# A change to a kernel

A Trainium2 kernel in Tile. Each change is traced through the code before it is run; then its result is given, and at the end why.

## The inputs

From the reference program:

~~~python
D_MODEL = 1024
BATCH = 1
SEQ = 1024
DEPTH = 1
N_MEM = 256
D_MIX = D_MODEL
POOL_WIDTH = D_MIX // 2
POOL_WINDOWS = (2, 4, 8, 16)
POOL_GROUPS = len(POOL_WINDOWS)
POOL_GROUP_DIM = POOL_WIDTH // POOL_GROUPS
SGU_WIDTH = D_MIX - POOL_WIDTH
SGU_HEADS = 4
SGU_HEAD_DIM = SGU_WIDTH // SGU_HEADS
CHUNK = 128
D_IN_PROJ = POOL_WIDTH + 2 * SGU_WIDTH
XATTN_HEADS = 4
XATTN_HEAD_DIM = D_MODEL // XATTN_HEADS
D_FF = 2816
CONV_WIDTH = 3
EPS = 1e-6
kernel_name = "hybrid_pool_sgu_memxattn_convffn"
_drawn_inputs = setup_inputs
def setup_inputs(seed: int = 0) -> dict:
    key = jax.random.key(seed)
    ks = jax.random.split(key, 24)
    f32 = jnp.float32
    n = lambda k, shape, s: (jax.random.normal(k, shape, f32) * s)
    gain = lambda k, shape: 1.0 + 0.05 * jax.random.normal(k, shape, f32)
    L = DEPTH
    return {
        "x": jax.random.normal(ks[0], (BATCH, SEQ, D_MODEL), f32),
        "mem": jax.random.normal(ks[1], (BATCH, N_MEM, D_MODEL), f32),
        "norm_mix_g": gain(ks[2], (L, D_MODEL)),
        "w_in": n(ks[3], (L, D_MODEL, D_IN_PROJ), D_MODEL ** -0.5),
        "pool_w": n(ks[4], (L, POOL_GROUPS, POOL_GROUP_DIM, POOL_GROUP_DIM), POOL_GROUP_DIM ** -0.5),
        "pool_scale": 1.0 + 0.1 * jax.random.normal(ks[5], (L, POOL_WIDTH), f32),
        "sgu_g": gain(ks[6], (L, SGU_WIDTH)),
        "sgu_w": n(ks[7], (L, SGU_HEADS, CHUNK, CHUNK), CHUNK ** -0.5),
        "sgu_b": 1.0 + 0.05 * jax.random.normal(ks[8], (L, SGU_HEADS, CHUNK), f32),
        "w_out": n(ks[9], (L, D_MIX, D_MODEL), D_MIX ** -0.5),
        "norm_xattn_g": gain(ks[10], (L, D_MODEL)),
        "mem_norm_g": gain(ks[11], (L, D_MODEL)),
        "wq": n(ks[12], (L, D_MODEL, D_MODEL), D_MODEL ** -0.5),
        "wk": n(ks[13], (L, D_MODEL, D_MODEL), D_MODEL ** -0.5),
        "wv": n(ks[14], (L, D_MODEL, D_MODEL), D_MODEL ** -0.5),
        "wo": n(ks[15], (L, D_MODEL, D_MODEL), D_MODEL ** -0.5),
        "norm_ffn_g": gain(ks[16], (L, D_MODEL)),
        "w_up": n(ks[17], (L, D_MODEL, 2 * D_FF), D_MODEL ** -0.5),
        "conv_w": n(ks[18], (L, CONV_WIDTH, 2 * D_FF), CONV_WIDTH ** -0.5),
        "conv_b": n(ks[19], (L, 2 * D_FF), 0.02),
        "w_down": n(ks[20], (L, D_FF, D_MODEL), D_FF ** -0.5),
        "final_norm_g": gain(ks[21], (D_MODEL,)),
    }
def setup_inputs(seed=0):
    import zlib
    import numpy as np
    out = dict(_drawn_inputs(seed))
    spreads = {}
    factors = {'sgu_g': 4.086,
     'sgu_b': 3.144,
     'norm_xattn_g': 8.0,
     'mem_norm_g': 8.0,
     'conv_b': 27.457,
     'norm_ffn_g': 8.0}
    for name, (base, spread) in spreads.items():
        noise = np.random.default_rng([zlib.crc32(name.encode()), seed]).standard_normal(out[name].shape)
        drawn = base * np.exp(spread * noise) if base else spread * noise
        out[name] = __import__('jax').numpy.asarray(drawn.astype(out[name].dtype))
    for name, factor in factors.items():
        out[name] = (out[name] * factor).astype(out[name].dtype)
    return out
~~~

## The kernel

This version passes the check below. Parts that the changes do not touch are left out, as marked.

~~~python
from contextlib import ExitStack
import concourse.bass as bass
import concourse.tile as tile
from concourse import mybir
from concourse.masks import make_identity
from concourse._compat import with_exitstack
F32 = mybir.dt.float32
F32R = mybir.dt.float32r
AF = mybir.ActivationFunctionType
ALU = mybir.AluOpType
AX = mybir.AxisListType
ET = mybir.EngineType
P = 128
D = 1024
S = 1024
M = 256
NT = S // P
KT = D // P
DFF = 2816
NF = DFF // P
EPS = 1e-6
WINDOWS = (2, 4, 8, 16)
NPAR = 8 * 4 + 4 + 4 + 44 * 4
@with_exitstack
def kernel_body(ctx: ExitStack, tc: tile.TileContext, a, out: bass.AP):
    nc = tc.nc
    pool = ctx.enter_context(tc.tile_pool(name="sb", bufs=1))
    ps_attn = ExitStack()
    psum = ps_attn.enter_context(
        tc.tile_pool(name="ps", bufs=2, space=bass.MemoryType.PSUM, reuse_waits="tile")
    )
    dram = ctx.enter_context(tc.tile_pool(name="dram", bufs=1, space=bass.MemoryType.DRAM))
    ctx.enter_context(tc.manual_schedule(engines={ET.PE, ET.SP}))
    slot = {}
    hslot = {}
    res = [pool.tile([P, D], F32, name=f"res{i}") for i in range(NT)]
    rawb = [pool.tile([P, 1024], F32, name=f"raw{i}") for i in range(2)]
    wb = [pool.tile([P, 1024], F32R, name=f"wb{i}") for i in range(4)]
    tb = [None] * 4
    def renew(i, dt):
        slot[i] = pool.tile([P, 2048], dt, tag=f"slot{i}", name=f"slot{i}")
    def renew_half(i, h, dt):
        hslot[i, h] = pool.tile([P, 1024], dt, tag=f"h{i}_{h}", name=f"h{i}_{h}")
    def renew_temp(i, dt):
        tb[i] = pool.tile([P, 1024], dt, tag=f"tb{i}", name=f"tb{i}")
    def renew_misc(dt):
        return pool.tile([P, 1024], dt, tag="misc", name="misc")
    def half(i, h):
        if i in slot:
            return slot[i][:, h * 1024 : (h + 1) * 1024]
        return hslot[i, h]
    def quarter(s, k):
        return half(s, k % 4 // 2)[:, k % 2 * 512 : k % 2 * 512 + 512]
    for i in range(16):
        if i == 7 or i > 11:
            for h in range(2):
                renew_half(i, h, F32R if i == 7 else F32)
        else:
            renew(i, F32R)
    for i in range(4):
        renew_temp(i, F32)
    misc = renew_misc(F32R)
    ident = pool.tile([P, P], F32, name="ident")
    ones = pool.tile([P, P], F32, name="ones")
    par = pool.tile([P, NPAR], F32, name="par")
    small = pool.tile([P, 192], F32, name="small")
    keep = pool.tile([P, 32], F32, name="keep")
    mhalf = pool.tile([P, 1], F32, name="mhalf")
    inv = pool.tile([P, 16], F32, name="inv")
    def f32(ap):
        return ap.bitcast(F32)
    def big():
        return psum.tile([P, 1024], F32, tag="big", name="big")
    def sm():
        return psum.tile([P, 512], F32, tag="sm", name="sm", bufs=4)
# ... lines 76 to 80 left out
    def tiny(n=1):
        if nsmall[0] + n > 192:
            nsmall[0] = 0
        i = nsmall[0]
        nsmall[0] += n
        return small[:, i : i + n]
    raws = [list(rawb)]
    nraw = [0]
    def raw():
        r = raws[0][nraw[0] % len(raws[0])]
        nraw[0] += 1
        return r
    nw = [0]
    def wpair():
        i = nw[0] % 2
        nw[0] += 1
        return wb[2 * i], wb[2 * i + 1]
    nt = [0]
    trange = [[0, 1, 2, 3]]
    def temp():
        t = tb[trange[0][nt[0] % len(trange[0])]]
        nt[0] += 1
        return t
    def mm(o, l, r, start, stop, more=False):
        i = nc.tensor.matmul(o, l, r, start=start, stop=stop, skip_group_check=more)
    def mm3(o, lh, ll, rh, rl, start, stop, more=False):
        mm(o, lh, rh, start, False, more)
        mm(o, lh, rl, False, False, more)
        mm(o, ll, rh, False, stop, more)
    def transpose(o, i_):
        i = nc.tensor.transpose(o, i_, ident)
    copied = [None]
    def split(src, hi, lo, scale=None):
        if scale is None:
            copied[0] = nc.scalar.copy(hi, src)
            nc.vector.tensor_tensor(lo, src, f32(hi), ALU.subtract)
        else:
            nc.scalar.activation(hi, src, AF.Copy, scale=scale)
            nc.vector.scalar_tensor_tensor(lo, src, scale, f32(hi), ALU.mult, ALU.subtract)
    def load(dst, src):
        nc.sync.dma_start(dst, src)
    def rstd_row(src, r, junk=None):
        ss, v = tiny(), tiny()
        nc.scalar.activation(temp() if junk is None else junk, src, AF.Square, accum_out=ss)
        nc.vector.tensor_scalar(v, ss, 1.0 / D, EPS, ALU.mult, ALU.add)
        nc.gpsimd.tensor_tensor(r, v, mhalf, ALU.pow)
        return r
    def stream(src_ap, k, parts=1):
        r = raw()
        load(r.rearrange("p (k n) -> p k n", k=k), src_ap)
        hi, lo = wpair()
        with tc.high_priority():
            for q in range(parts):
                c = slice(q * 1024 // parts, (q + 1) * 1024 // parts)
                split(r[:, c], hi[:, c], lo[:, c])
        return (hi.rearrange("p (k n) -> p k n", k=k), lo.rearrange("p (k n) -> p k n", k=k))
    nc.vector.memset(mhalf, -0.5)
# ... lines 138 to 145 left out
    def xT(t, k):
        v = lambda s: quarter(s, k)
        return v(4 * t + k // 4), v(4 * t + 2 + k // 4)
    vw = lambda k: tuple(slot[s + k // 4].rearrange("p (k n) -> p k n", k=4)[:, k % 4] for s in (8, 10))
    raws[0] = [half(s, h) for s in (12, 13, 14, 15) for h in (0, 1)] + list(rawb)
    def xload(t, kp):
        r = raw().rearrange("p (k n) -> p k n", k=2)
        load(r, a["xT"][t, kp])
        return r
    def xsplit(t, kp, r):
        for j in range(2):
            k = 2 * kp + j
            hi, lo = xT(t, k)
            split(r[:, j], hi, lo, pg1[:, k : k + 1])
    rx, rv = [], []
    for kp in range(4):
        r, q = (raw().rearrange("p (k n) -> p k n", k=2) for _ in range(2))
        for j in (0, 1) if kp < 2 else (slice(0, 2),):
# ... lines 164 to 166 left out
            load(q[:, j], a["w_v"][kp][:, j])
        rx.append(r)
        rv.append(q)
    load(par[:, 24:NPAR], a["params"][:, 24:NPAR])
    for i in range(4):
        load(res[i], a["x"][i])
    rxb = [xload(1, 0), xload(1, 1)]
    for kp in range(4):
        for j in range(2):
            k = 2 * kp + j
            split(rx[kp][:, j], *xT(0, k), pg1[:, k : k + 1])
            split(rv[kp][:, j], *vw(k))
    rxb += [xload(1, 2), xload(1, 3)]
    for i in range(4, 8):
# ... lines 181 to 184 left out
    for k in range(KT):
        wh, wl = vw(k)
        xh, xl = xT(0, k)
        for t in range(4):
            c = slice(t * P, (t + 1) * P)
            mm3(vps[t], xh[:, c], xl[:, c], wh, wl, k == 0, k == KT - 1)
    rstd1 = [rstd_row(res[i], keep[:, i : i + 1]) for i in range(4)]
    for kp in range(4):
# ... lines 193 to 195 left out
    def v_norm(i, ps):
        nc.scalar.activation(vn[i], ps, AF.Gelu, scale=rstd1[i])
        st, mv, vr, rs = tiny(6), tiny(2), tiny(), tiny()
        nc.vector.bn_stats(st, vn[i])
        nc.vector.bn_aggr(mv, st)
        nc.vector.tensor_scalar(vr, mv[:, 1:2], EPS, None, ALU.add)
        nc.gpsimd.tensor_tensor(rs, vr, mhalf, ALU.pow)
        nc.vector.tensor_scalar(vn[i], vn[i], mv[:, 0:1], rs, ALU.subtract, ALU.mult)
    for i in range(4):
        v_norm(i, vps[i])
    sgw = half(14, 0)[:, 0:512].rearrange("p (h t) -> p h t", h=4)
    sgb = half(14, 0)[:, 512:1024]
    load(sgw, a["sgu_w"])
    load(sgb, a["sgu_b"].broadcast_to([P, 512]))
# ... lines 210 to 212 left out
    for i in range(4, 8, 2):
        b = big()
        for j in range(2):
            c = slice((i + j - 4) * P, (i + j - 3) * P)
            for k in range(KT):
                xh, xl = xT(1, k)
                mm3(b[:, j * 512 : (j + 1) * 512], xh[:, c], xl[:, c], *vw(k), k == 0, k == KT - 1)
        for j in range(2):
            v_norm(i + j, b[:, j * 512 : (j + 1) * 512])
    wf = [[[dram.tile([P, 1024], F32, tag=f"wf{k}_{cc}_{x}", name=f"wf{k}_{cc}_{x}") for x in range(2)]
           for cc in range(2)] for k in range(7)]
    nform = [0]
    def form_load(cc):
        for j in range(2):
            for n in range(2):
                load(res[2 * j + n].rearrange("p (k n) -> p k n", k=2), a["w_out"][n, 2 + cc if j == 0 else cc])
    def make_form(f, s, hi, lo):
# ... lines 230 to 237 left out
        elif s == 6:
            minus(f22, f22, f12)
        split((f11, f12, f12, f21, f21, f22, f22)[s], hi, lo)
        return (0, 1, 2, 5, 3, 6, 4)[s]
    def form(cc, s):
        o = 4 + 2 * (nform[0] % 2)
        nform[0] += 1
        hi, lo = (res[o + x].bitcast(F32R) for x in range(2))
        return wf[make_form(res[:4], s, hi, lo)][cc], hi, lo
    def form_store(place, hi, lo):
        nc.sync.dma_start(place[0], f32(hi))
        nc.sync.dma_start(place[1], f32(lo))
    pu_raw = []
    def pu_load(m):
        if m < 8:
            r = raw()
            load(r.rearrange("p (k n) -> p k n", k=8), a["w_pu"][m])
            pu_raw.append(r)
    def in_proj(m):
        pu_load(m + 1)
        r = pu_raw[m]
        hi, lo = wpair()
        with tc.high_priority():
            for q in range(2):
                c = slice(q * 512, (q + 1) * 512)
                split(r[:, c], hi[:, c], lo[:, c])
        wh, wl = (x.rearrange("p (k n) -> p k n", k=8) for x in (hi, lo))
        b = big()
        for t in range(2):
            for k in range(KT):
                xh, xl = xT(t, k)
                mm3(b[:, t * 512 : (t + 1) * 512], wh[:, k], wl[:, k], xh, xl, k == 0, k == KT - 1)
        return b
    for i in range(8, 12):
        renew(i, F32)
    Ay = lambda j, cc: slot[8 + 2 * j + cc].rearrange("p (c n) -> p c n", c=2)
    plan = [(cc, s) for cc in (1, 0) for s in range(7)]
    made = []
    def form_steps(n):
        for _ in range(n):
            if len(made) == 2 or (made and not plan):
                form_store(*made.pop(0))
            if plan:
                if plan[0][1] == 0:
                    form_load(plan[0][0])
                made.append(form(*plan.pop(0)))
    plw = misc.rearrange("p (s g d) -> p s g d", s=2, g=4)
    pl = half(15, 0)[:, :512]
    load(pl, a["pool_w"])
    split(pl, misc[:, :512], misc[:, 512:])
    pu_load(0)
    trange[0] = [1, 2, 3]
# ... lines 290 to 321 left out
    for i in (14, 15):
        for h in range(2):
            renew_half(i, h, F32R)
    def window(g, b):
        win = WINDOWS[g]
        p = tb[1]
        nc.vector.tensor_tensor(p, b, R, ALU.mult)
        src, w, n = p, 1, 0
        bufs = [half(12, g % 2), half(13, g % 2)]
        while w < win:
            dst = bufs[n % 2]
# ... lines 333 to 338 left out
        nc.vector.scalar_tensor_tensor(src[:, e:], src[:, e:], 1.0 / win, p[:, e:], ALU.mult, ALU.subtract)
        split(src, tb[2], tb[3])
    def pool_out(g):
        b = big()
        for t in range(2):
            c = slice(t * 512, (t + 1) * 512)
            mm3(b[:, c], plw[:, 0, g], plw[:, 1, g], tb[2][:, c], tb[3][:, c], True, True)
        nc.scalar.activation(Ay(1, g // 2)[:, g % 2], b, AF.Copy, scale=pps[:, g : g + 1])
# ... lines 347 to 356 left out
    def add_res(i, n, ps):
        r = res[i][:, n * 512 : (n + 1) * 512]
        nc.vector.tensor_tensor(r, r, ps, ALU.add)
    four = lambda x: x.rearrange("p (c n) -> p c n", c=2)
    halves = lambda i: [half(i, h) for h in range(2)]
    class Seven:
        outs = ([(0, 0)], [(1, 1)], [(1, 0)], [(1, 0)], [(1, 1)], [(0, 0)], [(0, 1)])
        def __init__(self, part, forms, order, a_set, b_set, last=(5, 6)):
            self.part, self.forms, self.a_set, self.b_set = part, forms, a_set, b_set
            self.steps = [(k, cc) for k in (0, 1, 2, 3, 4, *last) for cc in order]
            self.in_val = (1, 3, 5) if last[0] == 5 else (1, 3)
            self.ops = {}
            self.bank = self.val = None
        def operands(self, d):
            if d >= 14:
                return
            k, cc = self.steps[d]
            B = self.b_set(d)
            for x in range(2):
                load(f32(B[x]), self.forms[k][cc][x])
            A = self.a_set(d)
            j, t = ((0, 0), (0, 1), (0, 1), (1, 1), (0, 0), (1, 0), (0, 1))[k]
            split(self.part(j, t, cc), four(A[0]), four(A[1]))
            self.ops[d] = [four(x) for x in (*A, *B)]
        def sums(self, d):
# ... lines 382 to 393 left out
        def evict(self, k, i):
            for t, n in self.outs[k]:
                add_res(4 * t + i, n, (self.val if k in self.in_val else self.bank)[i])
        def multiply(self, d, rows=range(4)):
            k, cc = self.steps[d]
            ah, al, bh, bl = self.ops[d]
            fresh = k in (0, 1, 5)
            for i in rows:
                cols = slice(i * P, (i + 1) * P)
                o = (self.val if k in self.in_val else self.bank)[i]
                for c in range(2):
                    first, last = d % 2 == 0 and c == 0, d % 2 == 1 and c == 1
                    mm3(o, ah[:, c, cols], al[:, c, cols], bh[:, c], bl[:, c], fresh and first, last, not fresh)
        def evict_step(self, d):
            if d >= 2:
                for i in (0, 1) if d % 2 == 0 else (2, 3):
                    self.evict(self.steps[d][0] - 1, i)
    def wide():
        v = [big(), big()]
        return [v[i // 2][:, i % 2 * 512 : i % 2 * 512 + 512] for i in range(4)]
# ... lines 414 to 433 left out
    def mem_split(q, r):
        for j in range(4):
            k = 4 * q + j
            split(r[:, j], memT[0][:, k], memT[1][:, k], pgm[:, k : k + 1])
    mem_diag = []
    def mem_row():
        b = big()
        for q in range(2):
            mm(b[:, q * P : (q + 1) * P], ones, mem_diag[q], True, True)
        nc.vector.tensor_copy(Rm, b[:, :256])
    rstd2 = {}
    def token_rstd(i):
        rstd2[i] = rstd_row(res[i], keep[:, 16 + i : 17 + i])
    mem_raw = []
    mem_first = []
    for d in range(14):
# ... lines 450 to 461 left out
        if d == 5:
            nc.vector.tensor_scalar(pg2s, pg2, 1.0 / 16, None, ALU.mult)
            for q in range(2):
                mem_raw.append(raw().rearrange("p (k m) -> p k m", k=4))
                load(mem_raw[q], a["memT"][:, 4 * q : 4 * q + 4])
        if d in (7, 8):
            mem_split(d - 7, mem_raw[d - 7])
            mem_raw.append(raw())
            load(mem_raw[-1], a["mem"][d - 7])
        if d in (9, 10):
# ... lines 472 to 477 left out
        if d in (11, 12):
            mem_first.append(stream(a["wk"][d - 11], 8))
        if d == 11:
            for q in range(2):
                mem_diag.append(misc[:, 256 + q * P : 256 + (q + 1) * P])
                nc.vector.tensor_scalar(mem_diag[q], ident, keep[:, 8 + q : 9 + q], None, ALU.mult)
        if d in (12, 13):
# ... lines 485 to 492 left out
    for i in range(8, 12):
        renew(i, F32R)
    for i in (12, 13):
        for h in range(2):
            renew_half(i, h, F32R)
    def mem_proj(w, dst):
        for q in range(4):
# ... lines 500 to 511 left out
            t = t.rearrange("p (j m) -> p j m", j=2)
            split(t, dst[0][:, 2 * q : 2 * q + 2], dst[1][:, 2 * q : 2 * q + 2])
    mem_proj(a["wk"], kT)
    mem_proj(a["wv"], vT)
    bf = [[dram.tile([P, 1024], F32, tag=f"bf{j}_{n}", name=f"bf{j}_{n}") for n in range(2)] for j in range(2)]
    wfa = [[[dram.tile([P, 1024], F32, tag=f"wfa{k}_{cc}_{x}", name=f"wfa{k}_{cc}_{x}") for x in range(2)]
            for cc in range(2)] for k in range(7)]
    renew(6, F32)
    for h in range(2):
        renew_half(7, h, F32)
    heads = [(n, h) for h in (1, 3, 0, 2) for n in range(2)]
    wo_raw = []
    def wo_load():
        if len(wo_raw) < len(heads):
            n, h = heads[len(wo_raw)]
            wo_raw.append(raw())
            load(wo_raw[-1].rearrange("p (k n) -> p k n", k=2), a["wo"][n, h])
    for _ in range(3):
        wo_load()
    def B_head(i):
# ... lines 532 to 534 left out
        with tc.high_priority():
            split(wo_raw[i], hi, lo)
        wh, wl = (w.rearrange("p (k n) -> p k n", k=2) for w in (hi, lo))
        f = half(6 + h // 2, n)
        for mt in range(2):
            b = sm()
# ... lines 541 to 549 left out
    def form_a(cc, s):
        quarters = [half(6 + j, n) for j in range(2) for n in range(2)]
        if (cc, s) == (1, 0):
            for q in range(4):
                load(quarters[q], bf[q // 2][q % 2])
        hi, lo = halves(4 + nform[0] % 2)
        nform[0] += 1
        return wfa[make_form(quarters, s, hi, lo)][cc], hi, lo
    def form_steps_a(n):
        for _ in range(n):
            if len(made) == 2 or (made and not plan_a):
                form_store(*made.pop(0))
            if plan_a:
                made.append(form_a(*plan_a.pop(0)))
    def turn(src, hi, lo):
        for q in range(2):
            b = sm()
            for j in range(4):
                k = 4 * q + j
                transpose(b[:, j * P : (j + 1) * P], src[:, k * P : (k + 1) * P])
            b = b.rearrange("p (k t) -> p k t", k=4)
            split(b, hi[:, 4 * q : 4 * q + 4], lo[:, 4 * q : 4 * q + 4])
    x2 = {}
    def x2_turn(i):
        t = temp()
        nc.vector.tensor_scalar(t, res[i], rstd2[i], None, ALU.mult)
        hi, lo = wpair()
        x2[i] = tuple(w.rearrange("p (k t) -> p k t", k=8) for w in (hi, lo))
        turn(t, *x2[i])
    def streams_done():
        x2_turn(0)
        raws[0] = list(rawb)
        nraw[0] = 0
        trange[0] = [0, 1, 2, 3]
    Aw = lambda dt: (half(8 + dt // 2, dt % 2), half(12 + dt // 2, dt % 2))
    for dt in range(KT):
        if dt == KT - 1:
            streams_done()
        wh, wl = stream(a["wqT"][dt], 8, 2)
        if dt % 2:
            bs = [sm(), sm()]
        else:
            b = big()
            bs = [b[:, :512], b[:, 512:]]
        for h in range(4):
            for j in range(2):
                k = 2 * h + j
                o = bs[h // 2][:, h % 2 * M : (h % 2 + 1) * M]
                mm3(o, wh[:, k], wl[:, k], kT[0][:, k], kT[1][:, k], j == 0, j == 1)
        if dt % 2:
            for q in range(2):
                split(bs[q], *(x[:, q * 512 : (q + 1) * 512] for x in Aw(dt)), pg2s[:, dt : dt + 1])
        else:
            split(b, *Aw(dt), pg2s[:, dt : dt + 1])
    pr = {}
    def scores(i):
        b = big()
        xh, xl = x2.pop(i)
        for n in range(2):
            c = slice(n * 512, (n + 1) * 512)
            for k in range(KT):
                ah, al = Aw(k)
                mm3(b[:, c], xh[:, k], xl[:, k], ah[:, c], al[:, c], k == 0, k == KT - 1)
        nm, sums, rc = tiny(4), tiny(4), tiny(4)
        nc.vector.tensor_reduce(nm, b.rearrange("p (h m) -> p h m", h=4), AX.X, ALU.max, negate=True)
        p = temp()
        for h in range(4):
            c = slice(h * M, (h + 1) * M)
            nc.scalar.activation(p[:, c], b[:, c], AF.Exp, bias=nm[:, h : h + 1], accum_out=sums[:, h : h + 1])
        nc.vector.reciprocal(rc, sums)
        p3 = p.rearrange("p (h m) -> p h m", h=4)
        nc.vector.tensor_tensor(
            p3, p3, rc.rearrange("p (h o) -> p h o", o=1).broadcast_to([P, 4, M]), ALU.mult
        )
        pr[i] = p
    for i in range(4):
        renew(i, F32)
    Pp = lambda j, cc: slot[2 * j + cc].rearrange("p (c n) -> p c n", c=2)
    def p_turn(i):
        src = pr.pop(i)
        for q in range(2):
            b = sm()
            for j in range(4):
                k = 4 * q + j
                transpose(b[:, j * P : (j + 1) * P], src[:, k * P : (k + 1) * P])
            b = b.rearrange("p (k t) -> p k t", k=4)
            for cc in range(2):
                nc.scalar.copy(Pp(q, cc)[:, :, i * P : (i + 1) * P], b[:, 2 * cc : 2 * cc + 2])
    nw[0] += 1
    x2_turn(1)
    for i in range(8):
        scores(i)
        form_steps_a(2)
        if i + 2 < 8:
            x2_turn(i + 2)
        if 1 <= i < 7:
            p_turn(i - 1)
    form_steps_a(2)
    p_turn(6)
    blk = {"B11": (0, 1), "B21": (2, 3), "B12": (4, 10), "B22": (5, 11),
           "T1": (14, 15), "T2": (8, 9), "T3": (12, 13), "T4": (6, 10)}
    def xb(name, k):
        return tuple(quarter(s, k) for s in blk[name])
    g3 = misc
    load(g3, a["g3"].broadcast_to([P, D]))
    trange[0] = [0, 1, 2, 3]
    xs = {}
    def norm3_a(i):
        t, ss, v, r = temp(), tiny(), tiny(), keep[:, i : i + 1]
        nc.scalar.activation(t, res[i], AF.Square, accum_out=ss)
        xs[i] = t, ss, v, r
    def norm3_b(i):
        t, ss, v, r = xs[i]
        nc.vector.tensor_scalar(v, ss, 1.0 / D, EPS, ALU.mult, ALU.add)
        nc.gpsimd.tensor_tensor(r, v, mhalf, ALU.pow)
    def norm3_c(i):
        t, ss, v, r = xs[i]
        nc.vector.scalar_tensor_tensor(t, res[i], r, g3, ALU.mult, ALU.mult)
    def x3_turn(i):
        src = xs.pop(i)[0]
        c = slice((i % 4) * P, (i % 4 + 1) * P)
        turned = []
        for q in range(2):
            b = sm()
            for j in range(4):
                k = 4 * q + j
                transpose(b[:, j * P : (j + 1) * P], src[:, k * P : (k + 1) * P])
            turned.append(b.rearrange("p (k t) -> p k t", k=4))
        for q, b in enumerate(turned):
            split(b, *(slot[s].rearrange("p (k n) -> p k n", k=4)[:, :, c] for s in blk[f"B{q + 1}{i // 4 + 1}"]))
        for q, b in enumerate(turned):
            s = (8 if i > 3 else 6) + q
            if s in slot:
                nc.scalar.copy(slot[s].rearrange("p (k n) -> p k n", k=4)[:, :, c], b)
            else:
                for h in range(2):
                    whole = half(s, h).rearrange("p (k n) -> p k n", k=2)
                    nc.scalar.copy(whole[:, :, c], b[:, 2 * h : 2 * h + 2])
    NC = NF // 2
    ring = [rawb[0][:, :512], rawb[0][:, 512:], rawb[1][:, :512], rawb[1][:, 512:], misc[:, :512]]
    rA11, rA21, rA22, rA12, rS1 = ring
    def hl(t):
        return t[:, :512], t[:, 512:]
    def blk4(ap):
        return ap.rearrange("p (k f) -> p k f", k=4)
    def load_pair(kind, c):
        f0, f1 = (kind * NF + 2 * c + j for j in range(2))
        load(blk4(rA11), a["w_up"][f0, :, 0:4])
        load(blk4(rA21), a["w_up"][f1, :, 0:4])
        load(blk4(rA22), a["w_up"][f1, :, 4:8])
        load(blk4(rA12), a["w_up"][f0, :, 4:8])
    def first_weights(kind):
        parts = wb if kind else halves(14) + halves(15)
        for r, w in zip((rA11, rA12, rA21, rA22), parts):
            split(r, *hl(w))
        return parts
    in_order = ExitStack()
    in_order.enter_context(tc.manual_schedule(engines={ET.DVE, ET.Activation}))
    A_sets = [None, 12, 8, 9, 12, 8, 9, 12, 8, 9, 12, 6, 0, 12]
    B_sets = [4, 13, 10, 11, 13, 10, 11, 13, 10, 11, 13, 7, 1, 13]
    att = Seven(
        lambda j, t, cc: Pp(j, cc)[:, :, t * 512 : (t + 1) * 512],
        wfa,
        (0, 1),
        lambda d: wb[2:] if d == 0 else halves(A_sets[d]),
        lambda d: halves(4) if d == 0 else halves(B_sets[d]),
        (6, 5),
    )
    att.operands(0)
    att.operands(1)
    att.bank = wide()
    wparts = {}
    for d in range(14):
        if d == 0:
            load_pair(1, 0)
            att.multiply(0)
            p_turn(7)
            att.sums(2)
            att.operands(2)
            att.sums(3)
            continue
        if d == 2:
            att.val = [sm() for _ in range(4)]
        if d == 9:
            renew(6, F32R)
            for h in range(2):
                renew_half(7, h, F32R)
        if d == 10:
            renew(0, F32R)
            renew(1, F32R)
            for i in (8, 9):
                renew(i, F32)
        if d < 10:
            att.operands(d + 2)
            att.sums(d + 3)
            att.multiply(d)
            att.evict_step(d)
        if d == 2:
            wparts[1] = first_weights(1)
            load_pair(0, 0)
        if d == 5:
            wparts[0] = first_weights(0)
        if d == 9:
            for i in range(4):
                att.evict(4, i)
                norm3_a(4 + i)
        if d == 10:
            for i in (4, 5):
                norm3_b(i)
                norm3_c(i)
            att.operands(12)
            norm3_b(6)
            norm3_b(7)
            att.multiply(10)
        if d == 11:
            x3_turn(4)
            norm3_c(6)
            att.multiply(11, (0, 1))
            att.evict(6, 0)
            att.evict(6, 1)
            x3_turn(5)
            att.multiply(11, (2, 3))
            att.evict(6, 2)
            att.evict(6, 3)
            att.operands(13)
            norm3_c(7)
        if d == 12:
            att.multiply(12, (0, 1))
            x3_turn(6)
            att.multiply(12, (2, 3))
            x3_turn(7)
        if d == 13:
            load_pair(0, 1)
            att.multiply(13)
    for i in range(4):
        att.evict(5, i)
        norm3_a(i)
    for i in range(4):
        renew(i, F32R)
    renew(6, F32)
    for h in range(2):
        renew_half(7, h, F32)
    ps_attn.close()
    psum = ctx.enter_context(
        tc.tile_pool(name="ps2", bufs=4, space=bass.MemoryType.PSUM, reuse_waits="tile")
    )
    bank = [psum.tile([P, 512], F32, tag=f"bank{q}", name=f"bank{q}", bufs=1) for q in range(4)]
    act = [[dram.tile([P, 1024], F32, tag=f"act{c}_{j}", name=f"act{c}_{j}") for j in range(2)] for c in range(NC)]
    def product(o, w, name, start=True, stop=True, more=False):
        wh, wl = (blk4(x) for x in hl(w))
        for k in range(4):
            xh, xl = xb(name, k)
            mm3(o, wh[:, k], wl[:, k], xh, xl, start and k == 0, stop and k == 3, more)
    H = [[tb[0], tb[1]], [tb[2], tb[3]]]
    ntv = [0]
    def conv_sum(kind, c, j):
        h, f = H[kind][j], kind * NF + 2 * c + j
        w = lambda q: pconv[:, f, q : q + 1]
        o = half(4, ntv[0] % 2)
        ntv[0] += 1
        stt = nc.vector.scalar_tensor_tensor
        nc.scalar.activation(o, h, AF.Identity, bias=w(3), scale=w(2))
        stt(o[:, 1:], h[:, : S - 1], w(1), o[:, 1:], ALU.mult, ALU.add)
        stt(o[:, 2:], h[:, : S - 2], w(0), o[:, 2:], ALU.mult, ALU.add)
        return o
    def conv_gate(kind, c, j, o):
        sg = half(7, j)
        if kind == 0:
            nc.scalar.activation(sg, o, AF.Silu)
        else:
            nc.vector.tensor_tensor(sg, sg, o, ALU.mult)
            nc.sync.dma_start(act[c][j], sg)
    def conv(kind, c, j):
        conv_gate(kind, c, j, conv_sum(kind, c, j))
    todo = [(kind, c, q) for c in range(1, NC) for kind in range(2) for q in range(7)]
    ready = {}
    nprep = [0]
    def prepare():
        if nprep[0] >= len(todo):
            return
        kind, c, q = todo[nprep[0]]
        w = wb[nprep[0] % 4]
        ready[kind, c, q] = w
        nprep[0] += 1
        sub = lambda o, x, y: nc.vector.tensor_tensor(o, x, y, ALU.subtract)
        with tc.high_priority():
            if q == 0 and (kind, c) != (0, 1):
                load_pair(kind, c)
            split((rA11, rA12, rA11, rA21, rS1, rA22, rA12)[q], *hl(w))
            if q == 0:
                nc.vector.tensor_tensor(rS1, rA21, rA22, ALU.add)
                sub(rA21, rA11, rA21)
                sub(rA11, rS1, rA11)
            if q == 1:
                sub(rA12, rA12, rA11)
    def pair(kind, c, after=None):
        X, Z, Y, V = val if kind else bank
        (c11, c12), (c21, c22) = (hl(H[kind][j]) for j in range(2))
        add = lambda o, x: nc.vector.tensor_tensor(o, o, x, ALU.add)
        def go(q, o, xname, start=True):
            product(o, ready.pop((kind, c, q)), xname, start, True, not start)
            prepare()
            if after is not None:
                after(q)
        go(0, X, "B11")
        nc.scalar.copy(c11, X)
        go(1, Z, "B21")
        add(c11, Z)
        go(2, X, "T2", False)
        nc.scalar.copy(c21, X)
        go(3, Y, "T3")
        add(c21, Y)
        go(4, X, "T1", False)
        nc.scalar.copy(c22, X)
        add(c22, Y)
        go(5, V, "T4")
        add(c21, V)
        conv(kind, c, 1)
        go(6, X, "B22", False)
        nc.scalar.copy(c12, X)
        conv(kind, c, 0)
    tt = nc.vector.tensor_tensor
    def plain(o, t, wa, wc):
        product(o, wa, f"B1{t + 1}", True, False)
        product(o, wc, f"B2{t + 1}", False)
    w11, w21, w12, w22 = (halves(i) for i in (6, 7, 8, 9))
    def xh(name, h):
        return tuple(half(s, h) for s in blk[name])
    (v11, v12, v21, v22), (g11, g12, g21, g22) = wparts[1], wparts[0]
    both = range(2)
    for h in both:
        tt(w22[h], w22[h], w12[h], ALU.subtract)
    for i in range(4):
        norm3_b(i)
        norm3_c(i)
    plain(bank[0], 1, v11, v12)
    plain(bank[1], 1, v21, v22)
    x3_turn(0)
    x3_turn(1)
    for h in both:
        split(w22[h], *xh("T3", h))
    plain(bank[2], 1, g11, g12)
    x3_turn(2)
    x3_turn(3)
    plain(bank[3], 1, g21, g22)
    for kind in (1, 0):
        for j in both:
            nc.scalar.copy(hl(H[kind][j])[1], bank[2 * (1 - kind) + j])
    renew(4, F32)
    val = [sm() for _ in range(4)]
    for h in both:
        tt(w12[h], w12[h], w11[h], ALU.subtract)
        tt(w11[h], w11[h], w22[h], ALU.add)
        tt(w21[h], w21[h], w11[h], ALU.subtract)
    plain(val[0], 0, g11, g12)
    nc.scalar.copy(hl(H[0][0])[0], val[0])
    plain(val[1], 0, g21, g22)
    nc.scalar.copy(hl(H[0][1])[0], val[1])
    sums0 = [conv_sum(0, 0, 0)]
    for h in both:
        split(w12[h], *xh("T1", h))
    plain(val[2], 0, v11, v12)
    prepare()
    prepare()
    renew(8, F32R)
    renew(9, F32R)
    for h in both:
        split(w11[h], *xh("T2", h))
    sums0.append(conv_sum(0, 0, 1))
    plain(val[3], 0, v21, v22)
    prepare()
    renew(6, F32R)
    for h in both:
        split(w21[h], *xh("T4", h))
    for j in both:
        nc.scalar.copy(hl(H[1][j])[0], val[2 + j])
        renew_half(7, j, F32)
    in_order.close()
    for j in both:
        conv_gate(0, 0, j, sums0[j])
    for j in both:
        conv(1, 0, j)
    big_tags = [0, 1, 2, 3, 8, 9, 6, 10, 5, 11, 4]
    small_tags = [(12, 0), (12, 1), (13, 0), (13, 1), (14, 0), (14, 1), (15, 0), (15, 1), (7, 0), (7, 1), None]
    G = [None] * NC
    U = [None] * NC
    def A(c, t, j):
        return act[c][j][:, t * 512 : (t + 1) * 512]
    def B(c, j, n):
        return a["w_down"][2 * c + j, :, n * 512 : (n + 1) * 512]
    def load_first(c):
        renew(big_tags[c], F32)
        G[c] = slot[big_tags[c]].rearrange("p (q n) -> p q n", q=4)
        load(G[c][:, 0], A(c, 0, 0))
        load(G[c][:, 1], B(c, 0, 0))
    def load_second(c):
        if small_tags[c] is None:
            u = renew_misc(F32)
        else:
            renew_half(*small_tags[c], F32)
            u = hslot[small_tags[c]]
        U[c] = u.rearrange("p (q n) -> p q n", q=2)
        load(U[c][:, 0], A(c, 1, 0))
        load(U[c][:, 1], B(c, 0, 1))
        load(G[c][:, 3], B(c, 1, 1))
    def load_third(c):
        load(G[c][:, 2], A(c, 1, 1))
    sets = [(tb, 0), (wb, 0), (wb, 2)] * 2 + [(tb, 2)]
    sets += [(tb, 0), (wb, 0), (wb, 2), (tb, 2)] * 18
    renewed = set()
    def operands(t, *srcs):
        bufs, i = sets[t]
        if bufs is tb and i not in renewed:
            renewed.add(i)
            renew_temp(i, F32R)
            renew_temp(i + 1, F32R)
        hi, lo = bufs[i], bufs[i + 1]
        if len(srcs) == 1:
            v = lambda x: x.rearrange("p (q n) -> p q n", q=2)
            split(srcs[0], v(hi), v(lo))
        else:
            for q in range(2):
                split(srcs[q], hi[:, q * 512 : (q + 1) * 512], lo[:, q * 512 : (q + 1) * 512])
        return hi, lo
    def multiply(o, w, i, start, stop, more):
        hi, lo = w
        cols = slice(i * P, (i + 1) * P)
        mm3(o, hi[:, cols], lo[:, cols], hi[:, 512:], lo[:, 512:], start, stop, more)
    sub = lambda o, x, y: nc.vector.tensor_tensor(o, x, y, ALU.subtract)
    none = lambda c: None
    def sum7(c):
        sub(U[c], U[c], G[c][:, 0::3])
    def sum6(c):
        tt(U[c][:, 0], G[c][:, 2], U[c][:, 0], ALU.add)
        sub(U[c][:, 1], G[c][:, 1], U[c][:, 1])
        load(G[c][:, 1], B(c, 1, 0))
    def sum4(c):
        sub(G[c][:, 1], G[c][:, 1], U[c][:, 1])
    def sum5(c):
        load(G[c][:, 2], A(c, 0, 1))
        tt(G[c][:, 0], G[c][:, 0], U[c][:, 0], ALU.add)
        sub(G[c][:, 1], G[c][:, 3], U[c][:, 1])
        load(U[c][:, 1], B(c, 1, 0))
    def sum3(c):
        sub(G[c][:, 2], G[c][:, 2], U[c][:, 0])
    products = [
        (none, lambda c: (G[c][:, 0:2],), bank, True, [(0, 0)]),
        (sum7, lambda c: (U[c],), val, True, [(1, 1)]),
        (sum6, lambda c: (U[c],), bank, False, [(1, 0)]),
        (sum4, lambda c: (G[c][:, 2], G[c][:, 1]), val, False, [(1, 0)]),
        (sum5, lambda c: (G[c][:, 0:2],), bank, False, [(1, 1)]),
        (none, lambda c: (G[c][:, 2], U[c][:, 1]), val, True, [(0, 0)]),
        (sum3, lambda c: (G[c][:, 2:4],), bank, False, []),
    ]
    STEPS = 7 * NC
    AHEAD, SUMS = 3, 5
    ops = {}
    later = {t: [] for t in range(STEPS + 1)}
    def at(t, f, *args):
        later[t].append((f, args))
    def prepare_step(t):
        if t < STEPS:
            k, c = divmod(t, NC)
            ops[t] = operands(t, *products[k][1](c))
    def sum_step(t):
        if t < STEPS:
            k, c = divmod(t, NC)
            products[k][0](c)
    def step(t):
        k, c = divmod(t, NC)
        banks, fresh = products[k][2:4]
        w = ops.pop(t)
        for i in range(4):
            multiply(banks[i], w, i, fresh and c == 0, c == NC - 1, not fresh)
        for f, args in later[t]:
            f(*args)
    gF = rawb[0]
    sums = {}
    early = {}
    small_of = {}
    def free(c):
        return slot[big_tags[c]][:, :1024]
    def square(i):
        small_of[i] = tiny(), tiny(), tiny()
        nc.scalar.activation(free(i - 4), res[i], AF.Square, accum_out=small_of[i][0])
    def power(i):
        ss, v, rs = small_of[i]
        nc.vector.tensor_scalar(v, ss, 1.0 / D, EPS, ALU.mult, ALU.add)
        nc.gpsimd.tensor_tensor(rs, v, mhalf, ALU.pow)
    def scaled(i):
        o = free(i - 4)
        nc.vector.scalar_tensor_tensor(o, res[i], small_of[i][2], gF, ALU.mult, ALU.mult)
        nc.sync.dma_start(out[i * P : (i + 1) * P], o)
    def seed(i):
        tt(bank[i], bank[i], res[i][:, 512:], ALU.add)
    def first_half(i):
        c = slice(0, 512)
        ss = tiny()
        early[i] = free(8 + i // 2)[:, i % 2 * 512 : i % 2 * 512 + 512]
        nc.scalar.activation(free(4 + i)[:, c], res[i][:, c], AF.Square, accum_out=ss)
        tt(early[i], res[i][:, c], gF[:, c], ALU.mult)
        sums[i] = tiny()
        nc.vector.tensor_scalar(sums[i], ss, D * EPS, None, ALU.add)
    tail = {}
    def last_square(i):
        v, ss, rs = tail[i] = tiny(), tiny(), tiny()
        nc.scalar.activation(free(4 + i)[:, 512:], bank[i], AF.Square, accum_out=ss)
        nc.vector.tensor_scalar(v, ss, sums[i], 1.0 / D, ALU.add, ALU.mult)
        nc.gpsimd.tensor_tensor(rs, v, mhalf, ALU.pow)
    def last_scale(i):
        o, rs = free(4 + i), tail[i][2]
        c = slice(512, D)
        nc.scalar.activation(o[:, :512], early[i], AF.Copy, scale=rs)
        nc.vector.scalar_tensor_tensor(o[:, c], bank[i], rs, gF[:, c], ALU.mult, ALU.mult)
        for q in (1, 0):
            cq = slice(q * 512, (q + 1) * 512)
            nc.sync.dma_start(out[i * P : (i + 1) * P, cq], o[:, cq])
    at(2, load_first, 10)
    at(2, load_second, 10)
    for c in range(3, 10):
        at(c - 3, load_second, c)
    for c in range(NC):
        at(c + 8, load_third, c)
    at(20, load, gF, a["gF"].broadcast_to([P, D]))
    for k in range(6):
        for i in range(4):
            for t, n in products[k][4]:
                at((k + 1) * NC + i, add_res, 4 * t + i, n, products[k][2][i])
    for i in range(4):
        at(57 + 2 * i, square, 4 + i)
        at(58 + 2 * i, power, 4 + i)
        at(59 + 2 * i, scaled, 4 + i)
        at(59 + i, seed, i)
        at(67 + i, first_half, i)
    for c in range(1, NC):
        pair(0, c)
        if c < NC - 1:
            pair(1, c)
    ctx.enter_context(tc.manual_schedule(engines={ET.DVE, ET.Activation}))
    c10 = NC - 1
    X, Z, Y, V = val
    (c11, c12), (c21, c22) = (hl(H[1][j]) for j in range(2))
    def go(q, o, xname, start=True):
        product(o, ready.pop((1, c10, q)), xname, start, True, not start)
        prepare()
    def add(o, x):
        tt(o, o, x, ALU.add)
    def conv_parts(j):
        h, f = H[1][j], NF + 2 * c10 + j
        w = lambda q: pconv[:, f, q : q + 1]
        o = half(4, j)
        stt = nc.vector.scalar_tensor_tensor
        sg = half(7, j)
        def shift():
            nc.scalar.activation(o, h, AF.Identity, bias=w(3), scale=w(2))
        def taps():
            stt(o[:, 1:], h[:, : S - 1], w(1), o[:, 1:], ALU.mult, ALU.add)
            stt(o[:, 2:], h[:, : S - 2], w(0), o[:, 2:], ALU.mult, ALU.add)
        def gate():
            tt(sg, sg, o, ALU.mult)
            nc.sync.dma_start(act[c10][j], sg)
        return shift, taps, gate
    shift0, taps0, gate0 = conv_parts(0)
    shift1, taps1, gate1 = conv_parts(1)
    go(0, X, "B11")
    load_first(0)
    load_first(1)
    nc.scalar.copy(c11, X)
    go(1, Z, "B21")
    load_first(2)
    load_first(3)
    add(c11, Z)
    go(2, X, "T2", False)
    load_first(4)
    load_first(5)
    nc.scalar.copy(c21, X)
    go(3, Y, "T3")
    for c in range(3):
        load_second(c)
    add(c21, Y)
    prepare_step(0)
    go(4, X, "T1", False)
    nc.scalar.copy(c22, X)
    add(c22, Y)
    prepare_step(1)
    go(5, V, "T4")
    load_first(6)
    load_first(7)
    add(c21, V)
    shift1()
    taps1()
    go(6, X, "B22", False)
    load_first(8)
    load_first(9)
    nc.scalar.copy(c12, X)
    prepare_step(2)
    gate1()
    shift0()
    for t in range(STEPS - 3):
        reuse = sets[t + AHEAD] == sets[t]
        if t == 1:
            taps0()
        if reuse:
            step(t)
        prepare_step(t + AHEAD)
        if t == 1:
            gate0()
        sum_step(t + SUMS)
        if not reuse:
            step(t)
    for i in range(4):
        for t in range(STEPS - 3, STEPS):
            multiply(bank[i], ops[t], i, False, t == STEPS - 1, True)
        last_square(i)
        if i:
            last_scale(i - 1)
    last_scale(3)
def _layout(x, mem, norm_mix_g, w_in, pool_w, pool_scale, sgu_g, sgu_w, sgu_b, w_out, norm_xattn_g, mem_norm_g,
            wq, wk, wv, wo, norm_ffn_g, w_up, conv_w, conv_b, w_down, final_norm_g):
    import numpy as np
    col = lambda v: np.asarray(v).reshape(-1, P).T
    w_in, conv_w, conv_b = (np.asarray(v)[0] for v in (w_in, conv_w, conv_b))
    x, mem = np.asarray(x)[0], np.asarray(mem)[0]
    cols = lambda w: w.reshape(8, P, -1, P).transpose(2, 1, 0, 3)
    w_p = cols(w_in[:, :512])
    conv = np.stack([conv_w[0], conv_w[1], conv_w[2], conv_b], axis=-1)
    g2 = col(norm_xattn_g[0])
    return {
        "params": np.concatenate(
            [col(norm_mix_g[0]), col(mem_norm_g[0]), g2, g2, col(sgu_g[0]), col(pool_scale[0]),
             conv.reshape(44, P, 4).transpose(1, 0, 2).reshape(P, 176)], axis=1),
        "x": x.reshape(8, P, D),
        "xT": x.T.reshape(4, 2, P, 2, 512).transpose(3, 0, 2, 1, 4),
        "w_v": w_in[:, 1024:].reshape(4, 2, P, 512).transpose(0, 2, 1, 3),
        "w_pu": np.concatenate([cols(w_in[:, 512:1024]), w_p[::-1]], axis=0),
        "pool_w": np.asarray(pool_w)[0].transpose(1, 0, 2).reshape(P, 512),
        "sgu_w": np.asarray(sgu_w)[0].transpose(2, 0, 1),
        "sgu_b": np.asarray(sgu_b)[0].reshape(1, 512),
        "w_out": np.asarray(w_out)[0].reshape(4, 2, P, 2, 512).transpose(3, 0, 2, 1, 4),
        "memT": mem.T.reshape(8, P, M).transpose(1, 0, 2),
        "mem": mem.reshape(2, P, D),
        "wk": cols(np.asarray(wk)[0]),
        "wv": cols(np.asarray(wv)[0]),
        "wqT": cols(np.asarray(wq)[0].T),
        "wo": np.asarray(wo)[0].reshape(4, 2, P, 2, 512).transpose(3, 0, 2, 1, 4),
        "g3": np.asarray(norm_ffn_g)[0].reshape(1, D),
# ... lines 1196 to 1199 left out
def kernel(**inputs):
# ... lines 1201 to 1206 left out
    for name, v in _layout(**inputs).items():
        v = _np.ascontiguousarray(v)
        arrays[f"in_{name}_dram"] = v
        aps[name] = nc.dram_tensor(f"in_{name}_dram", v.shape, mybir.dt.from_np(v.dtype), kind="ExternalInput").ap()
    out = nc.dram_tensor("out_0_dram", (S, D), F32, kind="ExternalOutput").ap()
# ... lines 1212 to 1216 left out
~~~

## The check

Each version is built for the chip and then run in the instruction-level simulator with its race detector on. The run must end, and the outputs must be finite and agree with the reference within bounds. A version can fail by a data race, a semaphore race, a deadlock, NaN or inf, wrong values, a read of memory that it has not written, or a refusal by the build. The simulator fills memory that was never written with NaN and refuses most reads of bytes that still belong to an earlier tile. Tile gives a tile its slot at its first write; tiles of one tag take their slots in the order in which the code first writes them, while other ready work may be reordered; a deadlock over slots is found when the kernel is built.

## Change 1, to the kernel above

~~~diff
--- before.py
+++ after.py
@@ -647,7 +647,7 @@
     form_steps_a(2)
     p_turn(6)
     blk = {"B11": (0, 1), "B21": (2, 3), "B12": (4, 10), "B22": (5, 11),
-           "T1": (14, 15), "T2": (8, 9), "T3": (12, 13), "T4": (6, 10)}
+           "T1": (9, 10), "T2": (4, 8), "T3": (12, 13), "T4": (6, 14)}
     def xb(name, k):
         return tuple(quarter(s, k) for s in blk[name])
     g3 = misc
@@ -805,7 +805,7 @@
     def conv_sum(kind, c, j):
         h, f = H[kind][j], kind * NF + 2 * c + j
         w = lambda q: pconv[:, f, q : q + 1]
-        o = half(4, ntv[0] % 2)
+        o = half(15, ntv[0] % 2)
         ntv[0] += 1
         stt = nc.vector.scalar_tensor_tensor
         nc.scalar.activation(o, h, AF.Identity, bias=w(3), scale=w(2))
@@ -895,32 +895,33 @@
     for kind in (1, 0):
         for j in both:
             nc.scalar.copy(hl(H[kind][j])[1], bank[2 * (1 - kind) + j])
-    renew(4, F32)
     val = [sm() for _ in range(4)]
     for h in both:
         tt(w12[h], w12[h], w11[h], ALU.subtract)
         tt(w11[h], w11[h], w22[h], ALU.add)
+    renew(9, F32R)
+    for h in both:
+        split(w12[h], *xh("T1", h))
         tt(w21[h], w21[h], w11[h], ALU.subtract)
+    renew(8, F32R)
+    for h in both:
+        split(w11[h], *xh("T2", h))
     plain(val[0], 0, g11, g12)
     nc.scalar.copy(hl(H[0][0])[0], val[0])
     plain(val[1], 0, g21, g22)
     nc.scalar.copy(hl(H[0][1])[0], val[1])
+    for j in both:
+        renew_half(15, j, F32)
     sums0 = [conv_sum(0, 0, 0)]
+    renew(6, F32R)
     for h in both:
-        split(w12[h], *xh("T1", h))
+        split(w21[h], *xh("T4", h))
+    sums0.append(conv_sum(0, 0, 1))
     plain(val[2], 0, v11, v12)
     prepare()
     prepare()
-    renew(8, F32R)
-    renew(9, F32R)
-    for h in both:
-        split(w11[h], *xh("T2", h))
-    sums0.append(conv_sum(0, 0, 1))
     plain(val[3], 0, v21, v22)
     prepare()
-    renew(6, F32R)
-    for h in both:
-        split(w21[h], *xh("T4", h))
     for j in both:
         nc.scalar.copy(hl(H[1][j])[0], val[2 + j])
         renew_half(7, j, F32)
@@ -929,7 +930,7 @@
         conv_gate(0, 0, j, sums0[j])
     for j in both:
         conv(1, 0, j)
-    big_tags = [0, 1, 2, 3, 8, 9, 6, 10, 5, 11, 4]
+    big_tags = [0, 1, 2, 3, 4, 8, 9, 10, 6, 5, 11]
     small_tags = [(12, 0), (12, 1), (13, 0), (13, 1), (14, 0), (14, 1), (15, 0), (15, 1), (7, 0), (7, 1), None]
     G = [None] * NC
     U = [None] * NC
@@ -1097,7 +1098,7 @@
     def conv_parts(j):
         h, f = H[1][j], NF + 2 * c10 + j
         w = lambda q: pconv[:, f, q : q + 1]
-        o = half(4, j)
+        o = half(15, j)
         stt = nc.vector.scalar_tensor_tensor
         sg = half(7, j)
         def shift():
~~~

### Trace

1. The hunks in order.
 - `blk`: T1 moves from (14,15) to (9,10), T2 from (8,9) to (4,8), T4 from (6,10) to (6,14).
 - `conv_sum`: output moves from `half(4, ..)` to `half(15, ..)`.
 - First-chunk section: `renew(4, F32)` goes; renewals of 9, 8, 6 and splits into T1, T2, T4 move earlier; `renew_half(15, j, F32)` is added.
 - `big_tags` is permuted.
 - `conv_parts`: `half(4, j)` becomes `half(15, j)`.

2. Dtypes of the new operand places. Slots 10 and 4 are F32R: 10 by `renew(i, F32R)` for 8..11, 4 from the first loop, and its only later renewal was the removed line. Halves of 14 are F32R by `renew_half(i, h, F32R)` for 14 and 15. Slots 9, 8, 6 get F32R before their splits. All six T operands are therefore written by `split` into F32R tiles, and `half(14, h)` resolves through `hslot`, since 14 never enters `slot`.

3. Does T2 or T1 destroy B12 = (4,10) while it is needed? B12 is read only by `plain(.., 1, ..)`, four times, the last being `plain(bank[3], 1, g21, g22)`. That is traced before the first write of `half(10, 0)`. `pair` uses B11, B21, T2, T3, T1, T4, B22 and never B12. The tracked write-after-read holds the split until PE is done.

4. Arithmetic. Raw sources are w11=6, w21=7, w12=8, w22=9, captured by `halves` before any renewal. w22 = B22-B12 and goes to T3. Then w12 = B12-B11 and w11 = B11+w22 for both h. `renew(9)` follows the last use of w22. T1 splits w12 into 9/10, and w21 -= w11 runs beside it with the final w11. `renew(8)` follows the last use of w12. T2 splits w11 into 4/8. `renew(6)` follows the last use of w11, and T4 splits w21 (tag 7) into 6/14. The values equal the earlier ones; no old handle is used after its successor's first write.

5. Gate weights: g11,g12 are halves of 14, g21,g22 halves of 15. T4 lo overwrites 14 after `plain(val[0], 0, g11, g12)`, the last reader. The first write to new 15_0 is the Identity activation in `sums0 = [conv_sum(0, 0, 0)]`, after `plain(val[1], 0, g21, g22)`. Both orders hold in the trace.

6. Could in-order ACT and DVE now wait on PE in a circle? ACT runs the bank copies, T1 hi, T2 hi, then the val[0] copy. T2 hi on slot 4 waits for plain on bank[3]; PE reaches that after `x3_turn(1)`, needing only B12/B22. PE's plain(val[0]) needs B11/B21 and free `sm` banks, released by the x3_turn(2) and (3) splits, earlier on both engines. T4 lo waits for val[0]'s plain, already queued. No PE instruction here needs T1, T2 or T4 before `pair(0, 1)`. The chain is acyclic.

7. Convolution buffers. `ntv` gives 15_0, 15_1 for `sums0`, then 15_0, 15_1 for `conv(1, 0, j)`; each gate read of the former is traced before the overwrite. `hl(H[0][0])` has both halves copied (val[0], bank[2]) before the first sum. The first taps read columns the activation wrote, so nothing unwritten is read.

8. Last chunk against `big_tags`.
 - After go(0), tags 0,1 (B11); after go(1), tags 2,3 (B21).
 - After go(2), tags 4,8, exactly T2.
 - After go(5), tags 9,10, T1, last read in go(4).
 - After go(6), tags 6,5: T4 hi read in go(5), B22 hi in go(6).
 - At t=2, tag 11, B22 lo, read in go(6).

 Every renewal in Python also follows the last `xb` lookup of the name. For the reuse of these slots SP waits on PE work already issued ahead.

9. Small tags: 12_0, 12_1, 13_0 load after go(3), T3's reader. 13_1 loads at t=0. 14_0 and 14_1 load at t=1 and 2, after go(5). 15_0 and 15_1 load at t=3 and 4. Does that hit the convolution? `conv_parts` captured its halves before renewal; `gate1` runs before the loop and `gate0` at t=1, so the sums are consumed first.

10. `free(c)` follows `big_tags[c]` just as `G[c]` does, so the tail's reuse (c=0..3, 4..7, 8..9) keeps its chunk-based timing. Slot sizes are unchanged, so space does not grow.

11. Weighing: no fault follows from the printed lines; the omitted parts of the kernel body stand ahead of these places. The riskiest new access is T4 lo over g11/g12 in slot 14, closed by `plain(val[0], 0, g11, g12)` standing before `split(w21[h], *xh("T4", h))`. The forecast is a pass.

Verdict before the run: it passes the check (chance of passing: 92 in 100).

### Result

The version passed the check.

## Why change 1 passed

A near version deadlocked:

~~~text
DeadlockException: Deadlock detected!
Tile slot9_4164 (needed by I-4165, InstTensorCopy from kernel.py::115) is waiting for a slot of tag 'slot9' (without tag= or offset=, a tile's tag is its name) of pool 'sb' (bufs=1); all of that tag's slots are held by slot9_3738.
If the tiles on a line above must be live at the same time, raise bufs= for their tag or give some of them another tag.
  line 1213, in kernel: with _tile.TileContext(nc) as tc:
~~~

From that version to this one:

~~~diff
--- before.py
+++ after.py
@@ -899,8 +899,8 @@
     for h in both:
         tt(w12[h], w12[h], w11[h], ALU.subtract)
+        tt(w11[h], w11[h], w22[h], ALU.add)
     renew(9, F32R)
     for h in both:
         split(w12[h], *xh("T1", h))
-        tt(w11[h], w11[h], w22[h], ALU.add)
         tt(w21[h], w21[h], w11[h], ALU.subtract)
     renew(8, F32R)
~~~

The tight place is the reuse of slot 9. `w22` is the old tile of that tag, and `split(w12[h], *xh("T1", h))` writes its high part into the new one, since T1 is now (9, 10). With `bufs=1`, the new tile gets its slot only when every reader of the old one is done.

In this version `tt(w11[h], w11[h], w22[h], ALU.add)` runs for both halves before `renew(9, F32R)`, so nothing later on the engines reads `w22`. The T3 splits of `w22` stand still earlier.

The near version put that add after the T1 split in the same loop. DVE and Activation are then under `manual_schedule`, so they keep code order. The `nc.scalar.copy` of the first T1 split needs `slot9_4164`, while `slot9_3738` waits for the add. The split's DVE subtract needs the copy's result and stands ahead of the add. The cycle closes. The message names the tag, both tiles and the TensorCopy; that the readers are the adds follows from the code. The deciding rule, one slot per tag given at first write, comes from the stated Tile behaviour and the message.

The other two renewals hold likewise: `renew(8, F32R)` follows the last use of `w12`, and `renew(6, F32R)` the last use of `w11`.

On a chip. No chip run of this version is shown, and a pass in the simulator leaves that open.

The trace in hindsight. The forecast was right. Step 4 decided it: "`renew(9)` follows the last use of w22". It did not spell out the DVE and Activation cycle that a later use would make.

Step 2 is false in "its only later renewal was the removed line": `load_first` also renews tag 4, through `big_tags`, as F32. That is after the last T2 read, so the operand dtypes stand.

Step 6 is false in saying that bank[3]'s product is reached "needing only B12/B22": it also reads g21 and g22, and `x3_turn(2)` and `x3_turn(3)`, which the step leaves out, precede it on PE. It is also incomplete in saying that the `sm` banks are "released by the x3_turn(2) and (3) splits": the `nc.scalar.copy` calls into slot 6 and the halves of 7 read the same banks after the splits. They too stand earlier in the code, so its conclusion holds, and the pass settles the doubt about a circle through PE in the simulator. No step leaned on left-out lines beyond step 11's remark.

To carry over. When a `bufs=1` tag is renewed in code whose engines keep program order, check that every read of the old tile, for all loop trips, stands before the first write of the new one, and that no same-engine instruction waiting on that write stands ahead of such a read.
